# A change to a kernel

A Trainium2 kernel in Tile. Each change is traced through the code before it is run; then its result is given, and at the end why.

## The inputs

From the reference program:

~~~python
D_MODEL = 1024
BATCH = 1
SEQ = 256
DEPTH = 1
D_CONV = D_MODEL
CONV_WIDTH = 3
HEAD_DIM = 64
HEADS_PER_GROUP = 8
DILATED_GROUPS = ((128, 1), (512, 4), (2048, 16))
N_ATTN_HEADS = HEADS_PER_GROUP * len(DILATED_GROUPS)
D_ATTN = N_ATTN_HEADS * HEAD_DIM
D_ATTN_OUT = HEADS_PER_GROUP * HEAD_DIM
BLOCK = 128
ROT_DIM = HEAD_DIM // 4
ROPE_THETA = 500000.0
PEER_HEADS = 8
PEER_N_KEYS = 128
PEER_N_EXPERTS = PEER_N_KEYS * PEER_N_KEYS
PEER_TOPK = 16
PEER_D_HALF = 128
PEER_D_QUERY = 2 * PEER_D_HALF
PEER_CHUNK = 128
RMS_EPS = 1e-6
DEPTH_2 = 2
N_A = DEPTH_2 // 2
N_B = DEPTH_2 - N_A
CONV_WIDTH_2 = 31
N_HEADS = 8
V_DIM = 2 * HEAD_DIM
QK_WIDTH = 2 * N_HEADS * HEAD_DIM
V_WIDTH = N_HEADS * V_DIM
N_BUCKETS = 32
MAX_DISTANCE = 128
Q_BLOCK = 128
N_EXPERTS = 16
N_GROUPS = 4
EXPERTS_PER_GROUP = N_EXPERTS // N_GROUPS
TOP_K = 2
D_EXPERT = 512
ALPHA = (2.0 * DEPTH_2) ** 0.25
BETA = (8.0 * DEPTH_2) ** -0.25
LN_EPS = 1e-5
_drawn_inputs = setup_inputs
def setup_inputs(seed=0):
    out = dict(first_inputs(seed))
    for name, value in second_inputs(seed + 1).items():
        if name != "x":
            out[name + "_2"] = value
    return out
def setup_inputs(seed=0):
    import zlib
    import numpy as np
    out = dict(_drawn_inputs(seed))
    spreads = {}
    factors = {'gate_bias': 3.278, 'a_b_pw1_2': 2.821, 'b_subln_g_2': 5.091}
    for name, (base, spread) in spreads.items():
        noise = np.random.default_rng([zlib.crc32(name.encode()), seed]).standard_normal(out[name].shape)
        drawn = base * np.exp(spread * noise) if base else spread * noise
        out[name] = __import__('jax').numpy.asarray(drawn.astype(out[name].dtype))
    for name, factor in factors.items():
        out[name] = (out[name] * factor).astype(out[name].dtype)
    return out
~~~

## The kernel

This version passes the check below. Parts that the changes do not touch are left out, as marked.

~~~python
import math
from contextlib import ExitStack
import numpy as np
import concourse.bass as bass
import concourse.tile as tile
from concourse import mybir
F32 = mybir.dt.float32
F32R = mybir.dt.float32r
F16 = mybir.dt.float16
I32 = mybir.dt.int32
U32 = mybir.dt.uint32
AF = mybir.ActivationFunctionType
OP = mybir.AluOpType
# ... lines 14 to 20 stand in the diff
S = 256
NEG = -1.0e30
TWO_PI = 2.0 * math.pi
ALPHA = 4.0 ** 0.25
GATE_SCALE = 1024.0
LAMBDA_INIT = 0.8 - 0.6 * math.exp(-0.3)
def pack_t(w, n=512):
    K, N = w.shape
    a = w.reshape(K // 512, 4, 128, N // n, n).transpose(3, 0, 2, 1, 4)
    return np.ascontiguousarray(a).reshape(N // n, K // 512, 128, 4 * n)
def pack_w(w):
    K, N = w.shape
    a = w.reshape(K // 128, 128, N // 128, 128).transpose(2, 1, 0, 3)
    return np.ascontiguousarray(a).reshape(N // 128, 128, K)
def pairs(a, n=2):
    return a.reshape(a.shape[0] // n, n, 128, a.shape[2])
def interleave(a, b, w=256):
    n = a.shape[1] // w
    parts = []
    for i in range(n):
        parts += [a[:, i * w:(i + 1) * w], b[:, i * w:(i + 1) * w]]
    return np.concatenate(parts, axis=1)
def cols(v):
    return np.ascontiguousarray(np.asarray(v).reshape(-1, 128).T)
SP = {}
def small_pack(i):
    parts = [
        ("norm_mix", cols(i["norm_mix"][0])), ("norm_ffn", cols(i["norm_ffn"][0])),
        ("final_norm", cols(i["final_norm"])),
        ("conv_w", np.concatenate([cols(i["conv_w"][0, j]) for j in range(3)], axis=1)),
        ("gate_bias", np.concatenate([cols(i["gate_bias"][0, j]) for j in range(2)], axis=1)),
        ("b_pw1", cols(i["a_b_pw1_2"][0])),
        ("b_dw", cols(i["a_b_dw_2"][0])),
        ("a_ln_g", cols(i["a_ln_g_2"][0])), ("a_ln_b", cols(i["a_ln_b_2"][0])),
        ("lm_g0", cols(i["ln_mix_g_2"][0])), ("lm_b0", cols(i["ln_mix_b_2"][0])),
        ("lm_g1", cols(i["ln_mix_g_2"][1])), ("lm_b1", cols(i["ln_mix_b_2"][1])),
        ("lf_g0", cols(i["ln_ffn_g_2"][0])), ("lf_b0", cols(i["ln_ffn_b_2"][0])),
        ("subln", cols(i["b_subln_g_2"][0])),
    ]
    at, out = 0, []
    for n, a in parts:
        SP[n] = (at, a.shape[1])
        at += a.shape[1]
        out.append(a)
    return np.ascontiguousarray(np.concatenate(out, axis=1))
def shape_consts():
    c = np.zeros((128, 300), np.float32)
    c[:, 284:300] = np.arange(128)[:, None] % 32 == np.arange(16)[None, :]
    m = np.zeros((128, 768), np.float32)
# ... lines 70 to 95 left out
def layout(i):
# ... lines 97 to 114 left out
    up = i["peer_up"][0].reshape(128, 64, 2, D)
# ... lines 116 to 118 left out
    z["w_pw1"] = pairs(pack_w(interleave(pw1[:, :D], pw1[:, D:])))
    z["w_pw2"] = pack_t(i["a_w_pw2_2"][0]).reshape(4, 128, 2048)
    z["w_k"] = pairs(pack_w(i["w_kv_2"][:, :D]))
    z["w_q"] = np.ascontiguousarray(pack_w(i["b_w_q_2"][0]).reshape(2, 4, 128, D).transpose(1, 0, 2, 3))
    z["w_v"] = pack_t(i["w_kv_2"][:, D:]).reshape(4, 128, 2048)
# ... lines 124 to 140 left out
class Kern:
    def __init__(self, tc, I, out, dbg=None):
        self.tc, self.nc, self.I, self.out, self.dbg = tc, tc.nc, I, out, dbg or {}
    def pool(self, es, name, bufs=1, space=None, **kw):
# ... lines 145 to 148 left out
    def setup(self, es):
        nc = self.nc
        self.cst = self.pool(es, "cst")
        I = self.I
        self.x = self.cst.tile([128, 2, D], F32, name="x")
        for tt in range(2):
# ... lines 155 to 166 left out
    def sp(self, name, j=0):
        at, n = SP[name]
        return self.small[:, at + j:at + j + 1]
    def squares(self, tt, n, junk=None):
# ... lines 171 to 178 left out
    def rms_norm(self, sb, xn):
# ... lines 180 to 182 left out
        nc.vector.tensor_scalar(v, v, 1.0 / D, 1e-6, op0=OP.mult, op1=OP.add)
# ... lines 184 to 189 left out
    def transpose_split(self, ps, xn, gain, between=None):
        nc = self.nc
        for kp in range(4):
            p = ps.tile([128, 2, S], F32, tag="pm", name="pt")
# ... lines 194 to 198 left out
            for k in (2 * kp, 2 * kp + 1):
                self.last_hi = nc.scalar.activation(self.XH[:, k], p[:, k % 2], AF.Copy, scale=self.sp(gain, k))
                if between:
                    self.tc.keep_in_program_order(self.last_hi)
                    between(k)
            for k in (2 * kp, 2 * kp + 1):
                nc.vector.scalar_tensor_tensor(self.XL[:, k], p[:, k % 2], self.sp(gain, k),
                                               self.XH[:, k].bitcast(F32), op0=OP.mult, op1=OP.subtract)
    def split(self, src, hi, lo):
        self.nc.scalar.copy(hi, src)
# ... lines 209 to 218 left out
    def part(self, raw, at, eng=None, pin=False):
# ... lines 220 to 228 left out
        copy = self.nc.scalar.copy(hi, src)
        if pin:
            self.tc.keep_in_program_order(copy)
        self.between()
        (eng or self.nc.vector).tensor_tensor(lo, src, hi.bitcast(F32), OP.subtract)
# ... lines 234 to 243 left out
    def t_parts(self, acc, raw, at, xh, xl, k0, nk, last, eng=None, first=0, tail=False):
        parts = []
        for j in range(nk):
            parts.append((k0 + j, self.part(raw, at + j * 512, eng=eng[j % len(eng)] if eng else None)))
            if tail and j == nk - 2:
                continue
            for tt in range(2):
                t = slice(tt * 128, (tt + 1) * 128)
                for k, (hi, lo) in parts:
                    self.mm3(acc[tt], xh[:, k, t], xl[:, k, t], hi, lo, start=k == first, stop=k == last)
            parts = []
    def w_tile(self, acc, raw, j, xh, xl, nk=8, eng=None, late=False):
        mm, after = self.nc.tensor.matmul, []
        for h in range(nk // 4):
            hi, lo = self.part(raw, j * nk * 128 + h * 512, eng=eng[h % len(eng)] if eng else None)
            for kk in range(4):
                c, k = slice(kk * 128, kk * 128 + 128), 4 * h + kk
                if late:
                    mm(acc, hi[:, c], xh[:, k], start=k == 0, stop=False)
                    mm(acc, lo[:, c], xh[:, k], start=False, stop=False)
                    after.append((hi[:, c], xl[:, k]))
                else:
                    self.mm3(acc, hi[:, c], lo[:, c], xh[:, k], xl[:, k], start=k == 0, stop=k == nk - 1)
        for n, (w, x) in enumerate(after):
            mm(acc, w, x, start=False, stop=n == nk - 1)
    def proj_t(self, ps, halves, xh, xl, tag="pm", eng=None):
        acc = [ps.tile([128, 512], F32, tag=tag, name="acc") for _ in range(2)]
        for j, src in enumerate(halves):
            self.t_parts(acc, self.load(src), 0, xh, xl, 4 * j, 4, 4 * len(halves) - 1, eng=eng)
# ... lines 273 to 279 left out
    def trig(self, sb):
# ... lines 281 to 284 left out
        self.tc.keep_in_program_order(nc.vector.tensor_copy(pf, pi))
# ... lines 286 to 293 left out
        for name, shift in (("sin", 0.0), ("cos", 0.25)):
# ... lines 295 to 299 left out
            nc.vector.tensor_scalar(n, a, magic, None, op0=OP.subtract)
# ... lines 301 to 309 left out
            self.tc.keep_in_program_order(nc.scalar.activation(t, q, AF.Sin))
            res.append(t)
# ... lines 312 to 314 left out
        for tt in range(2):
# ... lines 316 to 326 left out
    def phase_a(self):
        nc, tc, I = self.nc, self.tc, self.I
        with ExitStack() as es:
# ... lines 330 to 335 left out
            self.hold(ps, HA, src=zero)
            self.warm(wk, self.mhalf, AF.Square)
            xn = sb.tile([128, 2, D], F32, tag="v", name="xn")
# ... lines 339 to 344 left out
            def ahead(k):
                if k in KA:
                    ready.append(self.part(raw, 512 * len(ready), (nc.vector, nc.gpsimd)[len(ready) % 2], True))
            with ExitStack() as px:
# ... lines 349 to 359 left out
            def heads(c, t):
                for j2 in range(2):
                    p = ps.tile([128, 2, S], F32, tag="pm", name="pt")
# ... lines 363 to 367 left out
                    if c < 3:
                        for par in range(2):
                            r = slice(64 * par, 64 * par + 64)
                            nc.scalar.copy(qT[r, at:at + 2, par], p[r])
                    else:
                        nc.scalar.copy(kT[:, at:at + 2], p)
            t = None
            for c in range(9):
# ... lines 376 to 381 left out
                if c >= 6:
                    for tt in range(2):
                        nc.scalar.copy(v[:, tt, (c - 6) * 512:(c - 5) * 512], acc[tt])
                    continue
                t = wk.tile([128, 2, 512], F32, tag="qk", name="qk")
                for tt in range(2):
                    nc.scalar.copy(t[:, tt], acc[tt])
# ... lines 389 to 416 left out
            def transposed(p):
                res = []
                for g in range(3):
                    pt = ps.tile([128, 384], F32, tag="pm", name="pT")
                    for j, a0 in enumerate((g * 128, 384 + g * 256, 512 + g * 256)):
                        nc.tensor.transpose(pt[:, j * 128:(j + 1) * 128], p[:, a0:a0 + 128], self.ident)
                    res.append(wk.tile([128, 384], F32, tag="pts", name="pts", bufs=6))
                    if g == 1:
                        nc.vector.tensor_copy(res[g], pt)
                    else:
                        nc.scalar.copy(res[g], pt)
                return res
            def values(c, pts):
# ... lines 430 to 438 left out
                nc.scalar.copy(oH[:, c], o)
                nc.vector.tensor_sub(oL[:, c], o, oH[:, c].bitcast(F32))
            def conv(n, cs=[]):
                acc = self.proj_w(ps, I["w_cx"][n], XH, XL)
                if n % 2 == 0:
                    cs[:] = [wk.tile([128, 2, S], F32, tag="cs", name="cs")]
                    nc.scalar.copy(cs[0], acc)
# ... lines 446 to 448 left out
                for n in range(2 * j, 2 * j + 2):
                    nc.vector.tensor_scalar(cv[:, n], z[:, n, 2:], self.sp("conv_w", 16 + n), None, op0=OP.mult)
                    for i in (1, 0):
                        nc.vector.scalar_tensor_tensor(cv[:, n], z[:, n, i:i + S], self.sp("conv_w", 8 * i + n),
                                                       cv[:, n], op0=OP.mult, op1=OP.add)
            for c in range(4):
                pts = []
                for par in range(2):
                    p = scores(c, par)
                    conv(2 * c + par)
                    pts.append(transposed(p))
# ... lines 460 to 469 left out
            for j in range(4):
# ... lines 471 to 473 left out
                for n in range(2):
                    nc.scalar.activation(sg[:, n], ag[:, n], AF.Sigmoid, bias=self.sp("gate_bias", 2 * j + n))
# ... lines 476 to 479 left out
            for j in range(4):
# ... lines 481 to 483 left out
                for n in range(2):
                    nc.scalar.activation(sg[:, n], ag[:, n], AF.Sigmoid, bias=self.sp("gate_bias", 8 + 2 * j + n))
# ... lines 486 to 497 left out
    def norm_in(self, sb, ps, gain):
        xn = sb.tile([128, 2, D], F32, tag="xn", name="xn")
        self.rms_norm(sb, xn)
        self.transpose_split(ps, xn, gain)
    def peer_down_block(self, b):
# ... lines 503 to 507 left out
        for hf in range(2):
# ... lines 509 to 511 left out
            nc.scalar.copy(hi, src)
            (nc.gpsimd if self.on_pool(b) else nc.vector).tensor_tensor(lo, src, hi.bitcast(F32), OP.subtract)
# ... lines 514 to 524 left out
    def peer_up_block(self, b, g, G, acc):
# ... lines 526 to 530 left out
        hh = self.hp.tile([128, S], F32R, tag="hh", name="hh")
# ... lines 532 to 534 left out
        nc.scalar.copy(hh, h)
        nc.gpsimd.tensor_tensor(hl, h, hh.bitcast(F32), OP.subtract)
        for nh in range(2):
# ... lines 538 to 541 left out
            for tt in range(2):
                t = slice(tt * 128, tt * 128 + 128)
                self.mm3(acc[tt][nh], hh[:, t], hl[:, t], hi, lo, start=b == 0, stop=b == 127)
# ... lines 545 to 551 left out
    def peer_route(self, sb, psQ, psG, i1T, i2T, gT):
        nc, I = self.nc, self.I
# ... lines 554 to 560 left out
        for c in range(8):
# ... lines 562 to 568 left out
            nc.scalar.copy(qT, acc)
            if c % 4 == 0:
                tv = sb.tile([128, 2, 4, 2, 16], F32, tag="tv", name="tv", bufs=2)
                ti = sb.tile([128, 2, 4, 2, 16], U32, tag="ti", name="ti", bufs=2)
                tvs.append((tv, ti))
# ... lines 574 to 582 left out
        for h0 in (0, 4):
# ... lines 584 to 586 left out
            for tt in range(2):
# ... lines 588 to 609 left out
                nc.vector.tensor_scalar(r, r, 12582912.0, None, op0=OP.subtract)
# ... lines 611 to 613 left out
                nc.vector.tensor_tensor(ab[1], q, r, OP.subtract)
# ... lines 615 to 632 left out
        for src, dst in ((ii[0], i1T), (ii[1], i2T), (eg2, None)):
# ... lines 634 to 636 left out
            if dst is not None:
                nc.scalar.copy(dst, p)
# ... lines 639 to 643 left out
    def peer_gates(self, dst, hf, t0, i1T, i2T, gT, psG):
# ... lines 645 to 661 left out
        for q, d in enumerate(dst):
            n = 64 // len(dst)
            nc.scalar.activation(d, p[:, :, q * n:(q + 1) * n].rearrange("p t i -> p i t"), AF.Copy,
                                 scale=1.0 / GATE_SCALE)
    def phase_b(self):
        nc, tc, I = self.nc, self.tc, self.I
# ... lines 668 to 670 left out
        with ExitStack() as es:
# ... lines 672 to 682 left out
            xd = self.pool(es, "b_xd", space=DRAM).tile([2, 128, D], F32, name="xd")
            def downs(n):
                while len(done) < min(n, 128):
                    done.append(self.peer_down_block(len(done)))
            with ExitStack() as e2:
                sb = self.pool(e2, "b_q")
                self.spl = self.pool(e2, "b_spl", bufs=6)
                with ExitStack() as px:
# ... lines 691 to 736 left out
    def rows(self, g, name, eng):
        t = self.room([128, 2, D], name)
        r = self.I["rows"]
        eng.dma_start(t, bass.AP(tensor=r.tensor, offset=r.offset + g * D, ap=[[0, 128], [D, 2], [1, D]]))
# ... lines 741 to 744 left out
    def slot(self, shape, dt, name, of=None):
        a = self.st_free.pop(self.st_free.index(of) if of in self.st_free else 0)
        return self.st_pools[a].tile(shape, dt, tag="wt", name=name), a
# ... lines 748 to 759 left out
    def fill(self, n=None):
        while self.st_rel < self.st_n:
            self.st_free.append(self.st_a[self.st_rel])
            self.st_rel += 1
        end = len(self.st_q) if n is None else self.st_n + n
        while len(self.st_t) < end and len(self.st_free) > self.st_kept:
            t, a = self.slot([128, 2048], F32, "wt")
            self.st_a.append(a)
            src = self.st_q[len(self.st_t)]
            if not self.st_t:
                for a in range(2):
                    self.nc.sync.dma_start(t[:, a * 1024:(a + 1) * 1024], src[a])
            elif len(src.shape) == 3:
                self.nc.sync.dma_start(t.rearrange("p (a n) -> p a n", a=2), src.rearrange("a p n -> p a n"))
            else:
                self.nc.sync.dma_start(t, src)
            self.st_t.append(t)
    def stream(self):
        self.fill()
        self.st_n += 1
        return self.st_t[self.st_n - 1]
    def s_proj_w(self, ps, xh, xl, engs=None, late=0):
        raw = self.stream()
        acc = ps.tile([128, 2, S], F32, tag="pm", name="accw")
        for n in range(2):
            self.w_tile(acc[:, n], raw, n, xh, xl, eng=engs or (self.nc.vector, self.nc.gpsimd), late=n < late)
        return acc
    def s_proj_first(self, ps, xt):
        raw = self.stream()
        acc = ps.tile([128, 2, S], F32, tag="pm", name="accw")
        for k in range(8):
            self.nc.tensor.matmul(acc[:, 0], raw[:, k * 128:(k + 1) * 128], xt[:, k], start=k == 0, stop=k == 7)
        self.w_tile(acc[:, 1], raw, 1, self.XH, self.XL, late=True)
        return acc
    def s_proj_t(self, ps, xh, xl, tail=False):
        acc = [ps.tile([128, 512], F32, tag="pm", name="acc") for _ in range(2)]
        for j in range(2):
            self.t_parts(acc, self.stream(), 0, xh, xl, 4 * j, 4, 7, eng=(self.nc.vector, self.nc.gpsimd),
                         tail=tail and j == 1)
        return acc
    def hold(self, ps, n, tag="pm", src=None):
        t = ps.tile([128, 128], F32, tag=tag, name="hold")
        for _ in range(n):
            self.tc.keep_in_program_order(self.nc.tensor.matmul(t, src or self.ident, src or self.ident, start=True, stop=True))
    def ln_stats(self, sb):
        n = {}
        for name, w in (("st", 12), ("mv", 2)):
            n[name] = sb.tile([128, 2, w], F32, tag="ln" + name, name=name, bufs=1)
        return n["st"].rearrange("p t (a b) -> p t a b", a=2), n["mv"]
    def ln_rstd(self, sb, stats, eps=1e-5):
        nc = self.nc
        st, mv = stats
        v = sb.tile([128, 2], F32, tag="lnv", name="lnv", bufs=1)
# ... lines 813 to 834 stand in the diff
        return [[x[:, tt, 0:512], x[:, tt, 512:1024]] for tt in range(2)]
    def warm(self, sb, dep, fn):
        t = sb.tile([128, 1], F32, tag="warm", name="warm")
        self.nc.scalar.activation(t, dep, fn)
    def affine_rows(self, gb, steps):
        nc = self.nc
        for n in steps:
            tt, j = n // 2, n % 2
            self.tc.keep_in_program_order(
                nc.gpsimd.tensor_tensor(self.x[:, tt], self.x[:, tt], gb[:, j], (OP.mult, OP.add)[j]))
    def transpose_affine(self, ps, g, b, XT, split, between=None):
        nc = self.nc
        for kp in range(4):
            p = ps.tile([128, 2, S], F32, tag="pm", name="pt")
            for k2 in range(2):
                k = 2 * kp + k2
                for tt in range(2):
                    nc.tensor.transpose(p[:, k2, tt * 128:(tt + 1) * 128],
                                        self.x[:, tt, k * 128:(k + 1) * 128], self.ident)
            for k in (2 * kp, 2 * kp + 1):
                if kp % 2 and not split:
                    nc.scalar.activation(XT[:, k], p[:, k % 2], AF.Identity, bias=self.sp(b, k), scale=self.sp(g, k))
                else:
                    self.last_v = nc.vector.tensor_scalar(XT[:, k], p[:, k % 2], self.sp(g, k), self.sp(b, k),
                                                          op0=OP.mult, op1=OP.add)
            for k in (2 * kp, 2 * kp + 1) if split else ():
                self.last_hi = nc.scalar.activation(self.XH[:, k], p[:, k % 2], AF.Identity, bias=self.sp(b, k),
                                                    scale=self.sp(g, k))
                if between:
                    self.tc.keep_in_program_order(self.last_hi)
                    between(k)
                (nc.gpsimd if k < KP else nc.vector).tensor_tensor(self.XL[:, k], XT[:, k],
                                                                  self.XH[:, k].bitcast(F32), OP.subtract)
    def phase_c(self):
        nc, I = self.nc, self.I
        with ExitStack() as es:
            sb = self.pool(es, "c_sb")
            wk = self.pool(es, "c_wk", bufs=2)
            ps = self.pool(es, "c_ps", bufs=4, space=PSUM)
            on_v, on_g, on_t, first = (0, 1, 2, 3, 7), 5, (4, 6, 7), (0, 0, 16)
            work = [(m, i) for m in range(len(on_t)) for i in range(first[m], 31)]
            dg, todo, keep = [], list(enumerate(work)), self.tc.keep_in_program_order
            self.st_kept = 5 + NRC + (len(work) + 15) // 16
            def diags(n):
                for c, (m, i) in todo[:n]:
                    if c % 16 == 0:
                        dg.append(self.room([128, 16, 128], f"dg{c // 16}"))
                    keep(nc.scalar.activation(dg[-1][:, c % 16], self.ident, AF.Copy,
# ... lines 883 to 892 left out
            xn = self.room([128, 2, D], "xn")
            self.part_rooms(NRC)
            self.rms_norm(sb, xn)
            with self.tc.issue_after(self.last_sq.ins), self.tc.issue_after(self.last_pow.ins):
                ready = self.parts_ahead((nc.gpsimd,) * 3)
            with ExitStack() as px:
# ... lines 899 to 906 left out
            for j in range(4):
                engs = (nc.gpsimd, nc.vector if j < 2 else nc.gpsimd)
                with self.tc.issue_after(self.last_hi.ins) if j == 0 else ExitStack():
# ... lines 910 to 912 left out
                for n2 in range(2):
                    n = 2 * j + n2
                    sigs.append(nc.scalar.activation(sg[:, n2], ag[:, n2], AF.Sigmoid, bias=self.sp("b_pw1", 8 + n)))
                    glu = nc.vector.scalar_tensor_tensor(gl[:, n, 30:], aa[:, n2], self.sp("b_pw1", n), sg[:, n2],
                                                         op0=OP.add, op1=OP.mult)
                glus.append(glu)
            self.between = lambda: None
            for i, n in enumerate(on_v):
                with self.tc.issue_after(glus[min(i, 3)].ins):
                    nc.vector.tensor_scalar(y[:, n], gl[:, n, 0:S], wdw(n), self.sp("b_dw", n),
# ... lines 923 to 926 left out
            dw = [ps.tile([128, S], F32, tag="pm", name="dw") for _ in on_t]
            for i in range(31):
                if i == 0:
                    nc.scalar.activation(y[:, on_g], gl[:, on_g, 0:S], AF.Identity, bias=self.sp("b_dw", on_g),
# ... lines 931 to 941 left out
            for m, n in enumerate(on_t):
                if first[m]:
                    nc.vector.tensor_tensor(y[:, n], y[:, n], dw[m], OP.add)
                else:
                    nc.scalar.activation(y[:, n], dw[m], AF.Identity, bias=self.sp("b_dw", n))
# ... lines 947 to 950 left out
            for tt in range(2):
                with self.tc.issue_after(sigs[2].ins):
                    nc.scalar.activation(self.x[:, tt], xn[:, tt], AF.Copy, scale=ALPHA)
                keep(nc.gpsimd.tensor_tensor(self.x[:, tt], self.x[:, tt], fb[:, 0], OP.mult))
                keep(nc.gpsimd.tensor_tensor(self.x[:, tt], self.x[:, tt], fb[:, 1], OP.add))
            yt = [pt_.tile([128, 512], F32, name=f"yt{i}") for i in range(4)]
            for n in range(8):
                for tt in range(2):
                    nc.tensor.transpose(yt[2 * tt + n // 4][:, (n % 4) * 128:(n % 4) * 128 + 128],
                                        y[:, n, tt * 128:(tt + 1) * 128], self.ident)
            self.hold(ps, 16)
            yh = xn
            self.ln_hat(sb, yh, [yt[0:2], yt[2:4]])
            SH = sb.tile([128, 8, S], F32R, tag="gl", name="SH")
            SL = self.room([128, 8, S], "SL", F32R)
            for kp in range(4):
                p = ps.tile([128, 2, S], F32, tag="pm", name="pt")
                k2s = slice(2 * kp, 2 * kp + 2)
                for k2 in range(2):
                    k = 2 * kp + k2
                    for tt in range(2):
                        nc.tensor.transpose(p[:, k2, tt * 128:(tt + 1) * 128],
                                            yh[:, tt, k * 128:(k + 1) * 128], self.ident)
                    nc.scalar.activation(y[:, k], p[:, k2], AF.Silu, bias=self.sp("a_ln_b", k), scale=self.sp("a_ln_g", k))
                self.split(y[:, k2s], SH[:, k2s], SL[:, k2s])
            self.free("fb", "y", "xn")
            stats = self.stats = self.ln_stats(self.hat)
            for n in range(2):
                acc = self.s_proj_t(ps, SH, SL, tail=n == 1)
                for tt in range(2):
                    xs = self.x[:, tt, n * 512:(n + 1) * 512]
                    nc.vector.tensor_add(xs, acc[tt], xs)
                    nc.vector.bn_stats(stats[0][:, tt, n], xs)
            self.free("SL")
            self.free_parts()
            self.fill()
            self.warm(sb, stats[0][:, 0, 0, 0:1], AF.Sigmoid)
    def transposes(self, ps):
        for kp in range(4):
            p = ps.tile([128, 2, S], F32, tag="pm", name="pt")
            for k in (2 * kp, 2 * kp + 1):
                for tt in range(2):
                    self.nc.tensor.transpose(p[:, k % 2, tt * 128:(tt + 1) * 128],
                                             self.x[:, tt, k * 128:(k + 1) * 128], self.ident)
            yield kp, p
    def moe(self, l):
        nc, tc, I = self.nc, self.tc, self.I
        g, b = f"lm_g{l}", f"lm_b{l}"
        with ExitStack() as es:
# ... lines 1000 to 1012 stand in the diff
                at = SP[g][0] + k
                nc.tensor.matmul(lg[q, S:], self.rw[:, 32 * k:32 * k + 32], self.small[:, at:at + 9:8], start=k < 4, stop=False)
# ... lines 1015 to 1037 stand in the diff
                for n in range(n0, n1):
                    tt, k = n // 8, n % 8
                    tc.keep_in_program_order(
# ... lines 1041 to 1058 stand in the diff
            pr2 = sb.tile([128, 8, 6], F32, name="pr2")
            for o, a, c in ((slice(0, 2), slice(0, 4, 2), slice(1, 4, 2)), (slice(2, 4), slice(0, 2), slice(2, 4)),
                            (slice(4, 5), slice(0, 1), slice(3, 4)), (slice(5, 6), slice(1, 2), slice(2, 3))):
                nc.vector.tensor_add(pr2[:, :, o], sel[:, :, a], sel[:, :, c])
            gs = sb.tile([128, 2, 4], F32, name="gs")
            nc.vector.tensor_reduce(gs.rearrange("p t g -> p (t g)"), pr2, AX.X, OP.max)
            gm = sb.tile([128, 2], F32, name="gm")
            nc.vector.tensor_reduce(gm, gs, AX.X, OP.max)
            gm2 = sb.tile([128, 2], F32, name="gm2")
            for tt in range(2):
                nc.vector.scalar_tensor_tensor(gs[:, tt], gs[:, tt], gm[:, tt:tt + 1], self.con[:, 264:268],
                                               op0=OP.is_equal, op1=OP.mult)
            nc.vector.tensor_reduce(gm2, gs, AX.X, OP.max)
            for tt in range(2):
                nc.vector.tensor_scalar(gs[:, tt], gs[:, tt], gm2[:, tt:tt + 1], NEG, op0=OP.not_equal, op1=OP.mult)
            nc.vector.tensor_add(sel, sel, gs.rearrange("p t g -> p (t g)")[:, :, None].to_broadcast([128, 8, 4]))
            tv = sb.tile([128, 2, 8], F32, name="tv")
            ti = sb.tile([128, 2, 8], U32, name="ti")
            for tt in range(2):
                nc.vector.max(tv[:, tt], sel2[:, tt])
                nc.vector.max_index(ti[:, tt], tv[:, tt], sel2[:, tt])
            M = sb.tile([128, 2, 16], F32, name="M")
            M2 = sb.tile([128, 2, 16], F32, tag="pm_", name="M2")
            i16 = self.con[:, 268:284][:, None, :].to_broadcast([128, 2, 16])
            nc.vector.tensor_tensor(M, i16, ti[:, :, 0:1].to_broadcast([128, 2, 16]), OP.is_equal)
            nc.vector.tensor_tensor(M2, i16, ti[:, :, 1:2].to_broadcast([128, 2, 16]), OP.is_equal)
            nc.vector.tensor_add(M, M, M2)
# ... lines 1086 to 1092 stand in the diff
            def places(q):
                P[q] = sb.tile([128, 2, 4, 64], F32R, tag="P", name="P")
                for tt in range(2):
                    nc.vector.tensor_tensor(P[q][:, tt], self.con[:, 137:201][:, None, :].to_broadcast([128, 4, 64]),
                                            pm[:, tt, 4 * q:4 * q + 4][:, :, None].to_broadcast([128, 4, 64]),
                                            OP.is_equal)
            def gather(q):
                XE = sb.tile([128, 8, S], F32, tag="X", name="XE")
                for k in range(8):
                    p = ps.tile([128, S], F32, tag="pm", name="xe")
                    for tt in range(2):
                        for n, h in enumerate((HH, HL)):
                            nc.tensor.matmul(p, h[:, tt, k * 128:(k + 1) * 128],
                                             P[q][:, tt].rearrange("p a b -> p (a b)"),
                                             start=tt + n == 0, stop=tt + n == 2)
                    if k % 2:
                        nc.scalar.activation(XE[:, k], p, AF.Identity, bias=self.sp(b, k), scale=self.sp(g, k))
                    else:
                        xe = nc.vector.tensor_scalar(XE[:, k], p, self.sp(g, k), self.sp(b, k), op0=OP.mult, op1=OP.add)
                return XE, xe
            places(0)
            XE, xe = gather(0)
            gt = sb.tile([128, 2, 16], F32, name="gt")
            ws = sb.tile([128, 2], F32, name="ws")
            top = sb.tile([128, 1], F32, name="top")
            with tc.issue_after(xe.ins):
                nc.vector.tensor_reduce(top, pm, AX.XY, OP.max)
                nc.vector.tensor_tensor(gt, M, aff, OP.mult)
                nc.vector.tensor_reduce(ws, gt, AX.X, OP.add)
                nc.vector.reciprocal(ws, ws)
                nc.vector.tensor_tensor(gt, gt, ws[:, :, None].to_broadcast([128, 2, 16]), OP.mult)
            self.st_kept = 3
            sums = []
            for pr in range(8):
                if l == 0 and pr in (3, 5):
                    self.st_kept = 1
                if l == 0 and pr == 4:
                    self.load_bias()
                if l == 0 and pr == 6:
                    self.distance_bias(ps)
                if pr == 7:
                    if l == 0:
                        self.st_kept = KE
                    else:
                        self.fill()
                        gb = self.rows(8, "gb", nc.sync)
                c0 = (pr % 2) * 128
                hs = []
                for w in range(2):
                    acc = ps.tile([128, 512], F32, tag="pm", name="gu")
                    for k in range(8):
                        if k % 2 == 0:
                            wt = self.stream()
                        for e in range(2):
                            at = 1024 * e + 512 * (k % 2)
# ... lines 1148 to 1153 stand in the diff
                            self.moe_dense(l, ovi, XE, gt, co, wk, ps)
                if pr == 0:
                    wk = [self.room([128, 4, 512], f"wk{j}", (F32, F32R, F32R)[j]) for j in range(3)]
                h = wk[0][:, pr % 2]
                nc.scalar.activation(h, hs[0], AF.Silu)
                hm = nc.vector.tensor_tensor(h, hs[1], h, OP.mult)
                with tc.issue_after(hm.ins):
                    if pr == 0:
                        tp = ps.tile([128, 128], F32, tag="pm", name="tp")
                        nc.tensor.transpose(tp, top.to_broadcast([128, 128]), self.ident)
                        over = sb.tile([128, 1], F32, name="over")
                        nc.vector.tensor_reduce(over, tp, AX.X, OP.max)
                        ovi = sb.tile([128, 1], I32, name="ovi")
                        nc.vector.tensor_scalar(ovi, over, 64.5, None, op0=OP.is_gt)
                        keep = sb.tile([128, 1], F32, name="keep")
                        nc.vector.tensor_scalar(keep, over, 64.5, 1.0 / ALPHA, op0=OP.is_lt, op1=OP.mult)
                    if pr % 2 == 0:
                        PT = wk[2][:, pr // 2 % 2].rearrange("p (j s) -> p j s", s=S)
                        gsl = sb.tile([128, 2], F32, tag="gsl", name="gsl")
                        p = ps.tile([128, 2, S], F32, tag="pm", name="pt")
                        pg = ps.tile([128, 2, 2], F32, tag="pm", name="pg")
                        for j in range(2):
                            e2 = slice(2 * pr + 2 * j, 2 * pr + 2 * j + 2)
                            for tt in range(2):
                                oh = P[pr // 2][:, tt, 2 * j:2 * j + 2].rearrange("p a b -> p (a b)").bitcast(F32)
                                nc.tensor.transpose(p[:, j, tt * 128:(tt + 1) * 128], oh, self.ident)
                                nc.tensor.matmul(pg[:, j], oh, gt[:, tt, e2], start=tt == 0, stop=tt == 1)
                        nc.scalar.copy(PT, p)
                        for a in range(2):
                            r = slice(64 * a, 64 * a + 64)
                            nc.vector.tensor_scalar(gsl[r], pg[r, :, a], keep[r], None, op0=OP.mult)
                        if pr < 6:
                            places(pr // 2 + 1)
                    elif pr < 7:
                        XE, _ = gather(pr // 2 + 1)
                p = ps.tile([128, 4, 128], F32, tag="pm", name="pt")
                for f in range(4):
                    nc.tensor.transpose(p[:, f], h[:, f * 128:(f + 1) * 128], self.ident)
                hT = wk[0][:, 2].rearrange("p (f t) -> p f t", t=128)
                nc.scalar.copy(hT, p)
                yy = [ps.tile([128, 512], F32, tag="pm", name="yy") for _ in range(2)]
                for f in range(4):
                    wt = self.stream()
                    for nh in range(2):
                        for e in range(2):
                            at = 1024 * e + 512 * nh
                            nc.tensor.matmul(yy[nh][64 * e:64 * e + 64], hT[:, f, 64 * e:64 * e + 64],
                                             wt[:, at:at + 512], start=f == 0, stop=f == 3)
                ys = []
                for nh in range(2):
                    yh, yl = (wk[1][:, 2 * nh + j] for j in range(2))
                    gc = gsl[:, pr % 2:pr % 2 + 1]
                    nc.scalar.activation(yh, yy[nh], AF.Copy, scale=gc)
                    nc.vector.scalar_tensor_tensor(yl, yy[nh], gc, yh.bitcast(F32), op0=OP.mult, op1=OP.subtract)
                    ys.append((yh, yl))
                def add(pr=pr, PT=PT, ys=ys):
                    for nh in range(2):
                        for tt in range(2):
                            for n, y in enumerate(ys[nh]):
                                nc.tensor.matmul(co[tt][nh], PT[:, pr % 2, tt * 128:(tt + 1) * 128], y,
                                                 start=False, stop=pr == 7 and n == 1)
                sums.append(add)
            sums.pop()()
            self.free("wk0", "wk1", "wk2")
            self.st_kept = 0 if l else KE + 3
            stats, eps = self.stats, 1e-5 / ALPHA ** 2
            for nh in range(2):
                for tt in range(2):
                    nc.vector.bn_stats(stats[0][:, tt, nh], co[tt][nh])
            if l == 0:
                self.hold(ps, 18)
                self.ln_hat(sb, self.x, co, stats, eps)
            else:
                self.finish(sb, co, stats, gb, eps)
    def moe_dense(self, l, ovi, XT, gt, co, wk, ps):
        nc, tc, I = self.nc, self.tc, self.I
        rv = nc.values_load(ovi[0:1, 0:1], min_val=0, max_val=1)
        with tc.If(rv > 0):
            bank = [ps.tile([128, 512], F32, tag="pm", name=f"bank{j}") for j in range(3)]
            nc.vector.tensor_scalar(gt, gt, 1.0 / ALPHA, None, op0=OP.mult)
            for k in range(8):
# ... lines 1235 to 1237 left out
                nc.vector.tensor_scalar(XT[:, k], p, self.sp(f"lm_g{l}", k), self.sp(f"lm_b{l}", k),
# ... lines 1239 to 1242 left out
            for e in range(16):
                for tt in range(2):
# ... lines 1245 to 1255 left out
                    nc.scalar.copy(hT, p)
# ... lines 1257 to 1270 left out
    def early(self, sb, ps, tag):
        nc, I = self.nc, self.I
# ... lines 1273 to 1277 left out
        pr = sb.tile([128, 2, 64], F32, name="pr")
        keep = self.tc.keep_in_program_order
        keep(nc.vector.tensor_tensor(pr, lp[:, :, 0], lp[:, :, 1], OP.mult))
        sm = sb.tile([128, 2], F32, tag="esm", name="esm")
        nc.vector.tensor_reduce(sm, pr, AX.X, OP.add)
# ... lines 1283 to 1285 left out
        keep(nc.vector.tensor_scalar(self.sln, self.sp("subln"), 1.0 - LAMBDA_INIT, None, op0=OP.mult))
# ... lines 1287 to 1301 left out
    def distance_bias(self, ps):
        nc, hk = self.nc, self.hk
        self.bt = self.room([128, 8, S], "bt")
        for j in range(4):
            p = ps.tile([128, 2, S], F32, tag="pm", name="pb")
            nc.tensor.matmul(p, self.tri[:, 128:256], hk[:, 2 * j:2 * j + 2], start=True, stop=True)
            nc.scalar.copy(self.bt[:, 2 * j:2 * j + 2], p)
        self.free("hk")
    def phase_e(self):
        nc, I = self.nc, self.I
        with ExitStack() as es:
# ... lines 1313 to 1321 left out
            def ahead(k):
                if k in KB:
                    ready.append(self.part(raw, 1024 + 512 * len(ready), PE[len(ready)], True))
            PE = (nc.vector, nc.gpsimd, nc.gpsimd)
            with ExitStack() as px:
# ... lines 1327 to 1331 left out
            for j in range(2):
                for h in range(2):
                    with ExitStack() as first:
                        if j + h == 0:
                            first.enter_context(self.tc.issue_after(self.last_hi.ins))
                            first.enter_context(self.tc.issue_after(self.last_v.ins))
# ... lines 1338 to 1340 left out
                    nc.scalar.copy(kT[:, 4 * j + 2 * h:4 * j + 2 * h + 2], acc)
            for z in range(2):
                for par in range(2):
                    self.tc.keep_in_program_order(
                        nc.gpsimd.memset(qz[64 - 64 * par:128 - 64 * par, z, :, par], 0.0))
            v = self.room([128, 2, D], "v")
            for n in range(2):
                acc = self.s_proj_t(ps, self.XH, self.XL)
                for tt in range(2):
                    nc.scalar.copy(v[:, tt, n * 512:(n + 1) * 512], acc[tt])
# ... lines 1351 to 1353 left out
            def queries(a):
# ... lines 1355 to 1357 left out
                for par in range(2):
                    r = slice(64 * par, 64 * par + 64)
                    nc.scalar.copy(qz[r, a % 2, :, par], acc[r])
            def scores(h):
                a, par = h // 2, h % 2
                pm, c = [], wk.tile([128, 2, 2], F32, tag="c", name="c")
                for m in range(2):
# ... lines 1365 to 1377 left out
                    pm.append(p)
# ... lines 1379 to 1385 left out
            def values(h, p):
# ... lines 1387 to 1394 left out
                nc.scalar.copy(pts, pt)
# ... lines 1396 to 1399 left out
            def norm(a):
                on = wk.tile([128, 4, 128], F32, tag="on", name="on", bufs=1)
# ... lines 1402 to 1408 left out
                p = ps.tile([128, 2, S], F32, tag="pm", name="pt")
# ... lines 1410 to 1414 left out
                nc.vector.scalar_tensor_tensor(oT_l[:, hs], p, self.sln, oT_h[:, hs].bitcast(F32),
                                               op0=OP.mult, op1=OP.subtract)
            def product(kh, n):
                acc = [ps.tile([128, 512], F32, tag="pm", name="acc") for _ in range(2)]
# ... lines 1419 to 1442 left out
            stats = self.stats = self.ln_stats(self.hat)
            for n in range(2):
                product(1, n)
                for tt in range(2):
                    nc.vector.bn_stats(stats[0][:, tt, n], self.x[:, tt, n * 512:(n + 1) * 512])
# ... lines 1448 to 1450 left out
            self.warm(sb, stats[0][:, 0, 0, 0:1], AF.Sigmoid)
    def finish(self, sb, parts, stats, gb, eps):
        nc = self.nc
        keep = self.tc.keep_in_program_order
        mv, r = self.ln_rstd(sb, stats, eps)
        h = [(tt, j, slice(j * 512, (j + 1) * 512)) for tt in range(2) for j in range(2)]
        for i in range(6):
            if i < 4:
                tt, j, n = h[i]
                nc.vector.scalar_tensor_tensor(self.x[:, tt, n], parts[tt][j], mv[:, tt, 0:1], gb[:, 0, n],
                                               op0=OP.subtract, op1=OP.mult)
# ... lines 1462 to 1466 left out
    def second(self, start):
        I = self.I
        with ExitStack() as es:
            pools = [self.pool(es, f"wt{n}", bufs=b) for n, b in enumerate((4, NW - 4))]
            self.start_stream(pools, [0] * 4 + [1] * (NW - 4))
# ... lines 1472 to 1498 left out
def emit(tc, I, out, dbg=None, start="A", stop="E"):
    with ExitStack() as es:
# ... lines 1501 to 1503 left out
        with ExitStack() as e2:
# ... lines 1505 to 1521 left out
def kernel(**inputs):
# ... lines 1523 to 1526 left out
    I = {n[3:]: nc.dram_tensor(n, a.shape, mybir.dt.from_np(a.dtype), kind="ExternalInput").ap()
         for n, a in arrays.items()}
    out = nc.dram_tensor("out_0_dram", (S, D), F32, kind="ExternalOutput").ap()
# ... lines 1530 to 1532 left out
    return r.results[0]["out_0_dram"].reshape(1, S, D)
~~~

## The check

Each version is built for the chip and then run in the instruction-level simulator with its race detector on. The run must end, and the outputs must be finite and agree with the reference within bounds. A version can fail by a data race, a semaphore race, a deadlock, NaN or inf, wrong values, a read of memory that it has not written, or a refusal by the build. The simulator fills memory that was never written with NaN and refuses most reads of bytes that still belong to an earlier tile. Tile gives a tile its slot at its first write; tiles of one tag take their slots in the order in which the code first writes them, while other ready work may be reordered; a deadlock over slots is found when the kernel is built.

## Change 1, to the kernel above

~~~diff
--- before.py
+++ after.py
@@ -14,7 +14,7 @@
 AX = mybir.AxisListType
 KA, KB, KP = (3, 5, 7), (1, 3), 6
 LB, LC, LE = 2, 2, 2
-NW, NRC, KE, NRES, HA = 21, 3, 5, 16, 16
+NW, NRC, KE, NRES, HA = 21, 3, 5, 0, 16
 PSUM = bass.MemoryType.PSUM
 DRAM = bass.MemoryType.DRAM
 D = 1024
@@ -813,22 +813,24 @@
         r = sb.tile([128, 2], F32, tag="lnr", name="lnr", bufs=1)
         for tt in range(2):
             nc.vector.bn_aggr(mv[:, tt], st[:, tt].rearrange("p a b -> p (a b)"))
-        nc.vector.tensor_scalar(v, mv[:, :, 1], eps, None, op0=OP.add)
+        self.last_v = nc.vector.tensor_scalar(v, mv[:, :, 1], eps, None, op0=OP.add)
         nc.gpsimd.tensor_tensor(r, v, self.mhalf.to_broadcast([128, 2]), OP.pow)
         return mv, r
-    def ln_hat(self, sb, dst, parts, stats=None, eps=1e-5):
+    def ln_hat(self, sb, dst, parts, stats=None, eps=1e-5, rstd=None, after=None):
         nc = self.nc
         if stats is None:
             stats = self.ln_stats(sb)
             for tt in range(2):
                 for j, p in enumerate(parts[tt]):
                     nc.vector.bn_stats(stats[0][:, tt, j], p)
-        mv, r = self.ln_rstd(sb, stats, eps)
+        mv, r = rstd or self.ln_rstd(sb, stats, eps)
         m = sb.tile([128, 1], F32, tag="lnm", name="lnm", bufs=1)
-        nc.vector.scalar_tensor_tensor(m, mv[:, 1, 0:1], -1.0, r[:, 1:2], op0=OP.mult, op1=OP.mult)
+        with self.tc.issue_after(after[0]) if after else ExitStack():
+            nc.vector.scalar_tensor_tensor(m, mv[:, 1, 0:1], -1.0, r[:, 1:2], op0=OP.mult, op1=OP.mult)
         for j in range(2):
             n = slice(j * 512, (j + 1) * 512)
-            nc.vector.tensor_scalar(dst[:, 0, n], parts[0][j], mv[:, 0, 0:1], r[:, 0:1], op0=OP.subtract, op1=OP.mult)
+            with self.tc.issue_after(after[1]) if after else ExitStack():
+                nc.vector.tensor_scalar(dst[:, 0, n], parts[0][j], mv[:, 0, 0:1], r[:, 0:1], op0=OP.subtract, op1=OP.mult)
             nc.scalar.activation(dst[:, 1, n], parts[1][j], AF.Identity, bias=m, scale=r[:, 1:2])
         return mv, r
     def halves(self, x):
@@ -1000,13 +1002,16 @@
             sb = self.pool(es, f"d{l}_sb")
             pc = self.pool(es, f"d{l}_pc", bufs=1, space=PSUM)
             ps = self.pool(es, f"d{l}_ps", bufs=4, space=PSUM)
+            mv, r = self.ln_rstd(sb, self.stats)
+            va = self.last_v.ins
             XG = sb.tile([128, 8, S], F32, tag="HH", name="XG")
             for kp, p in self.transposes(ps):
                 for k in (2 * kp, 2 * kp + 1):
                     if kp < 3:
                         nc.scalar.activation(XG[:, k], p[:, k % 2], AF.Copy, scale=self.sp(g, k))
                     else:
-                        nc.vector.tensor_scalar(XG[:, k], p[:, k % 2], self.sp(g, k), None, op0=OP.mult)
+                        with tc.issue_after(va):
+                            xg = nc.vector.tensor_scalar(XG[:, k], p[:, k % 2], self.sp(g, k), None, op0=OP.mult)
             lg = ps.tile([128, S + 2], F32, tag="pm", name="lg")
             for k in range(8):
                 q = slice(32 * (k % 4), 32 * (k % 4) + 32)
@@ -1015,23 +1020,35 @@
             for k in range(8):
                 q = slice(32 * (k % 4), 32 * (k % 4) + 32)
                 nc.tensor.matmul(lg[q, 0:S], self.rw[:, 32 * k:32 * k + 32], XG[:, k], start=False, stop=k >= 4)
-            mv, r = self.ln_hat(sb, self.x, self.halves(self.x), self.stats)
-            HH = sb.tile([128, 2, D], F32R, tag="HH", name="HH")
-            HL = sb.tile([128, 2, D], F32R, name="HL")
-            hh = []
-            for tt in range(2):
-                hh.append(nc.scalar.copy(HH[:, tt], self.x[:, tt]))
-                nc.gpsimd.tensor_tensor(HL[:, tt], self.x[:, tt], HH[:, tt].bitcast(F32), OP.subtract)
             lgs = sb.tile([128, S + 2], F32, tag="P", name="lgs")
-            nc.vector.tensor_copy(lgs, lg)
+            lc = nc.vector.tensor_copy(lgs, lg)
+            self.ln_hat(sb, self.x, self.halves(self.x), self.stats, rstd=(mv, r), after=(xg.ins, lc.ins))
             al = ps.tile([128, 4, 16], F32, tag="pm", name="al")
             for j in range(4):
                 rows = lgs[:, j * 128:(j + 1) * 128] if j < 2 else lgs[:, S + j - 2:S + j - 1].to_broadcast([128, 128])
                 nc.tensor.matmul(al[:, j], rows, self.con[:, 284:300], start=True, stop=True)
+            aff = sb.tile([128, 2, 16], F32, name="aff")
+            rs = sb.tile([128, 2, 16], F32, tag="pm_", name="rs")
+            nc.vector.tensor_copy(rs, al[:, 2:4])
+            nmu = sb.tile([128, 2], F32, name="nmu")
+            nc.vector.tensor_scalar(nmu, mv[:, :, 0], -1.0, None, op0=OP.mult)
+            for tt in range(2):
+                nc.vector.scalar_tensor_tensor(aff[:, tt], rs[:, 0], nmu[:, tt:tt + 1], al[:, tt],
+                                               op0=OP.mult, op1=OP.add)
+            for tt in range(2):
+                nc.vector.scalar_tensor_tensor(aff[:, tt], aff[:, tt], r[:, tt:tt + 1], rs[:, 1],
+                                               op0=OP.mult, op1=OP.add)
+            sig = nc.scalar.activation(aff, aff, AF.Sigmoid)
+            HH = sb.tile([128, 2, D], F32R, tag="HH", name="HH")
+            HL = sb.tile([128, 2, D], F32R, name="HL")
+            for tt in (1, 0):
+                with tc.issue_after(sig.ins) if tt == 0 else ExitStack():
+                    hh = nc.scalar.copy(HH[:, tt], self.x[:, tt])
+                tc.keep_in_program_order(nc.gpsimd.tensor_tensor(HL[:, tt], self.x[:, tt], HH[:, tt].bitcast(F32), OP.subtract))
             XT = sb.tile([128, 8, S], F32, tag="X", name="XT")
             for kp, p in self.transposes(ps):
                 for k in (2 * kp, 2 * kp + 1):
-                    with tc.issue_after(hh[1].ins):
+                    with tc.issue_after(hh.ins):
                         nc.scalar.activation(XT[:, k], p[:, k % 2], AF.Identity, bias=self.sp(b, k), scale=self.sp(g, k))
             co = [[pc.tile([128, 512], F32, name=f"co{tt}{nh}") for nh in range(2)] for tt in range(2)]
             def residual(n0, n1):
@@ -1041,18 +1058,6 @@
                         nc.tensor.matmul(co[tt][k // 4][:, k % 4 * 128:k % 4 * 128 + 128],
                                          XT[:, k, tt * 128:(tt + 1) * 128], self.ident, start=k % 4 == 0, stop=False))
             residual(0, NRES)
-            aff = sb.tile([128, 2, 16], F32, name="aff")
-            rs = sb.tile([128, 2, 16], F32, tag="pm_", name="rs")
-            nc.scalar.copy(rs, al[:, 2:4])
-            nmu = sb.tile([128, 2], F32, name="nmu")
-            nc.vector.tensor_scalar(nmu, mv[:, :, 0], -1.0, None, op0=OP.mult)
-            for tt in range(2):
-                nc.vector.scalar_tensor_tensor(aff[:, tt], rs[:, 0], nmu[:, tt:tt + 1], al[:, tt],
-                                               op0=OP.mult, op1=OP.add)
-            for tt in range(2):
-                nc.vector.scalar_tensor_tensor(aff[:, tt], aff[:, tt], r[:, tt:tt + 1], rs[:, 1],
-                                               op0=OP.mult, op1=OP.add)
-            nc.scalar.activation(aff, aff, AF.Sigmoid)
             sel = sb.tile([128, 8, 4], F32, name="sel")
             sel2 = sel.rearrange("p (t g) e -> p t (g e)", t=2)
             nc.vector.tensor_add(sel2, aff, self.rb[:, None, :].to_broadcast([128, 2, 16]))
@@ -1086,7 +1091,6 @@
             pp = ps.tile([128, 2, 16], F32, tag="pm", name="pp")
             nc.tensor.matmul(pp, self.tri[:, 0:128], M, start=True, stop=False)
             nc.tensor.matmul(pp[:, 1], self.con[:, 137:138].to_broadcast([128, 128]), M[:, 0], start=False, stop=True)
-            residual(NRES, 16)
             pm = sb.tile([128, 2, 16], F32, tag="pm_", name="pm_")
             nc.vector.scalar_tensor_tensor(pm, pp, 1.0, M, op0=OP.add, op1=OP.mult)
             P = {}
@@ -1148,6 +1152,8 @@
                             nc.tensor.matmul(acc[64 * e:64 * e + 64], XE[:, k, c0 + 64 * e:c0 + 64 * e + 64],
                                              wt[:, at:at + 512], start=k == 0, stop=k == 7)
                     hs.append(acc)
+                    if pr + w == 0:
+                        residual(NRES, 16)
                     if sums:
                         sums.pop()()
                         if pr == 1:
~~~

### Trace

1. Hunks in order.
 - `NRES` goes from 16 to 0; it is used only by `residual(0, NRES)` and `residual(NRES, 16)`.
 - `ln_rstd` records `self.last_v`. `ln_hat` takes a ready `(mv, r)` and two instructions to issue after.
 - `moe` calls `ln_rstd` before the transposes. The kp = 3 scaling of `XG` on VectorE issues after `va`.
 - `ln_hat` moves behind the copy of `lg` into `lgs` (tag "P"). The `aff` chain (`rs` of tag "pm_", `al` in PSUM) moves ahead of `HH`/`HL`; the `rs` copy goes from ScalarE to VectorE. The `HH`/`HL` loop runs tt = 1, 0.
 - The old `aff` block goes.
 - `residual(NRES, 16)` after `pp` goes.
 - A new `residual(NRES, 16)` stands in the expert loop at `pr + w == 0`. It reads `XT` (tag "X") and writes the four `co` banks.

2. Early statistics. `mv, r = self.ln_rstd(sb, self.stats)` reads `st`, filled by `bn_stats` at the end of the phases that set `self.stats`. `self.last_v` is set inside that call before `va` is taken. `xg` is bound at kp = 3, k = 6 and again at k = 7, so `xg.ins` exists when `ln_hat` is called. Could `issue_after` close a loop? The order is `va`, then `xg`, then `m`; `lg` matmuls read `XG`, then `lc`, then `dst[:, 0]`. Every edge points forward in the code. Nothing is circular here.

3. In-place write of `self.x`. `ln_hat` overwrites `self.x`, which the first `transposes` read. Tile tracks that write after read, and the transposes stand earlier in the code. The XG scaling uses PSUM tiles, not `self.x`. For tt = 1, `scalar.activation` needs `m` and `r`, both written before it. No stale operand arises.

4. The affinities. `al` is written by four matmuls from `lgs`. `rs` takes `al[:, 2:4]` on VectorE, which may read PSUM. Each `scalar_tensor_tensor` then has `rs` in SBUF and `al` in PSUM, so only one tensor input comes from PSUM, the limit the Trainium skill gives. `nmu[:, tt:tt + 1]` and `r[:, tt:tt + 1]` are [128, 1] fp32 scalars. `aff` is written for both tt before the second pass reads it, and `sig` precedes `sel2`. These operands are legal and written.

5. Slots of the other tags. "HH": `XG` is last read by the eight `lg` matmuls, which come before the first `HH` copy. "P": `lgs` is last read by the `al` matmuls, before `places(0)`. "pm_": `rs` is last read by the second `aff` pass, before `M2`; `M2` ends in `M`, before `pm`. "pm" in PSUM with four slots: p0 to p3, `lg`, `al`, four transpose tiles, `pp`. `al` is now released earlier than before. None of these makes an earlier instruction wait on a later one.

6. `HH`/`HL` order. With tt = 1 first and tt = 0 after `sig`, `hh` ends as the tt = 0 copy, and the `XT` activations issue after it. Both copies read the normalised `self.x`. `sig` needs only `al`, `rs`, `mv` and `r`, none of which needs `HH`. This closes at once.

7. Tag "X". `sb = self.pool(es, f"d{l}_sb")` takes the signature's `bufs=1`. `XT = sb.tile([128, 8, S], F32, tag="X", name="XT")` and `XE = sb.tile([128, 8, S], F32, tag="X", name="XE")` name no count of their own, so both use one slot. `XE` gets it at its first write only when every access to `XT` is finished. Where is the last access now?

 Before the change, `residual(0, 16)` ran right after `XT` was filled, so its 16 matmuls released `XT` ahead of `gather(0)`. With `NRES` = 0 that call is `range(0, 0)` and issues nothing, and the call after `pp` is removed. All 16 readers, n = 0 (tt 0, k 0) to n = 15 (tt 1, k 7), now stand after `hs.append(acc)` at pr = 0, w = 0.

8. The chain at that point. `gather(0)`, k = 0: three matmuls fill `xe`, then `tensor_scalar(XE[:, 0], p, ...)` on VectorE is the first write of `XE`. It needs the slot held by `XT`. k = 1 to 3 fill the other PSUM slots if free; at the latest k = 4 needs a PSUM slot whose reader is the blocked write.
 The gate-up matmuls at pr = 0, w = 0 read `XE[:, k, c0 + 64 * e:...]`, 16 of them, so they wait for `XE`. The residual matmuls come after them on TensorE, each wrapped in `tc.keep_in_program_order(`. So: `XE` waits for `XT` to be released, the release waits for residual n = 15, residual waits its turn behind the gate-up matmuls, and those wait for `XE`. That is a cycle.

9. Can it open? Only if the residual matmuls were hoisted ahead of the gather, since `XT` and `ident` are ready by then and other ready work may be reordered. The wrapper pins exactly these matmuls to their program order, and that place is behind readers of `XE`. A dependence on the order among the pinned ones alone would leave room, but nothing printed gives the wrapper that weaker sense. `XE` cannot take another address either, because the pool has one buffer for the tag.

10. The sums themselves. At pr = 0 `sums` is empty, and `add` for pr = 0 first runs at pr = 1, w = 0, after the residual. `start=k % 4 == 0` clears the bits of each `co` bank once, and the other three column blocks overwrite where bits are clear. Had the order been reachable, the accumulation would be right. The same loop shape stands for l = 1.

11. Weighing. Values, operands and the other tags close. The move of the `XT` readers past the first use of `XE`, with one slot for tag "X" and pinned matmuls, leaves the slot waiting on work that waits for the slot. It does not depend on timing, and it would be met when the kernel is built, before any number is computed. The forecast is a deadlock over the "X" slot; the remaining doubt is how strictly the pinning holds.

Verdict before the run: it deadlocks (chance of passing: 6 in 100).

### Result

The version deadlocked.

~~~text
DeadlockException: Deadlock detected!
Tile wt_16148 (needed by I-16149, InstDMACopy from kernel.py::775) is waiting for a slot of tag 'wt' (without tag= or offset=, a tile's tag is its name) of pool 'wt0' (bufs=4); all of that tag's slots are held by wt_15048, wt_15116, wt_15179, wt_15620.
Tile XE_16057 (needed by I-16063, InstTensorScalarPtr from kernel.py::1115) is waiting for a slot of tag 'X' of pool 'd0_sb' (bufs=1); all of that tag's slots are held by XT_15987.
Tile xe_16082 (needed by I-16083, InstMatmult from kernel.py::1109) is waiting for a slot of tag 'pm' of pool 'd0_ps' (bufs=4); all of that tag's slots are held by xe_16058, xe_16064, xe_16070, xe_16076.
Tile wt_16166 (needed by I-16167, InstDMACopy from kernel.py::775) is waiting for a slot of tag 'wt' (without tag= or offset=, a tile's tag is its name) of pool 'wt1' (bufs=17); all of that tag's slots are held by wt_15614, wt_15616, wt_15618, wt_15622, wt_15624, wt_15626, wt_15731, wt_15733, wt_15735, wt_15769, wt_15809, wt_15843, wt_15881, wt_15883, wt_15885, wt_15887, wt_15889.
If the tiles on a line above must be live at the same time, raise bufs= for their tag or give some of them another tag.
  line 1536, in kernel: with tile.TileContext(nc) as tc:
~~~

## Trying a fix

Steps 7 to 9 found this. The message's XE_16057, blocked by XT_15987 in tag 'X' (bufs=1), is that cycle; the four xe tiles holding 'pm' and both 'wt' lines follow from it. The residual reads must precede `gather(0)`, which needs no second 8 KiB buffer.

~~~diff
--- before.py
+++ after.py
@@ -1092,4 +1092,5 @@
             nc.tensor.matmul(pp, self.tri[:, 0:128], M, start=True, stop=False)
             nc.tensor.matmul(pp[:, 1], self.con[:, 137:138].to_broadcast([128, 128]), M[:, 0], start=False, stop=True)
+            residual(NRES, 16)
             pm = sb.tile([128, 2, 16], F32, tag="pm_", name="pm_")
             nc.vector.scalar_tensor_tensor(pm, pp, 1.0, M, op0=OP.add, op1=OP.mult)
@@ -1153,6 +1154,4 @@
                                              wt[:, at:at + 512], start=k == 0, stop=k == 7)
                     hs.append(acc)
-                    if pr + w == 0:
-                        residual(NRES, 16)
                     if sums:
                         sums.pop()()
~~~

All 16 readers of `XT` now stand between `pp` and `gather(0)`, so the slot frees before `XE` is first written. They need only `XT`, `ident` and the four `co` banks, and still precede every `add`. No tile or byte is added, and `NRES` = 0 still puts them behind the routing sums. The remaining risk is a second fault that the build stop hid in the early statistics or the pinned `HL` order. Chance of passing: 88 in 100.

The patched version passed the check.

The pass confirms that releasing `XT` before `gather(0)` ends the cycle, and that nothing else in change 1 fails the check; the patched version was not run on a chip. It does not test the pinning alone. The patch cures the fault for the check. It gives up placing the sums behind the first gate-up product. The call `residual(0, NRES)` with `NRES` = 16 would be another place before `gather(0)`.

## Why change 1 failed

Rule, from the build's message and the code: a one-slot tag cannot pass to its next tile while a reader of the old tile is ordered behind readers of the new one. Before change 1 the slot and the pin were the same; `residual(0, NRES)` with `NRES` = 16 protected the lines, because it issued all 16 reads ahead of `gather(0)`.

On a chip. The build stops while the instructions are being ordered, so no program exists and nothing reaches a chip.

The trace in hindsight. The forecast was right, and by the real cause. Steps 7 and 8 decided it, and the pass with the `XT` readers moved ahead of `gather(0)` bears them out.

Step 4 is false in "Each `scalar_tensor_tensor` then has `rs` in SBUF and `al` in PSUM": only two of the four read `al`; the second pass reads `aff` and `rs`, both in SBUF. Step 8 is false in "three matmuls fill `xe`": the loops over two `tt` and over `HH` and `HL` issue four, which leaves the cycle as traced.

Step 9 rested on a guess about how strictly the pin binds. The deadlock fits the strict reading, though no line of the message names the pin and the patched version does not test it. The 'wt' waits were not foreseen; they were gone once the 'X' cycle was opened. No second fault appeared.

To carry over. When a change moves the last readers of a tile later, check whether a later tile of the same one-slot tag is first written before them, and whether a pin, an added edge or a data dependence puts those readers behind work that needs the later tile.
